# A change to a kernel

A Trainium2 kernel in Tile. Each change is traced through the code before it is run; then its result is given, and at the end why.

## The inputs

From the reference program:

~~~python
D_MODEL = 1024
BATCH = 1
SEQ = 1024
DEPTH = 1
DEC_BATCH = 8
DEC_SEQ = 4
PAST_LEN = 8192
PAGE_SIZE = 128
HEAD_DIM = 64
N_HEADS = D_MODEL // 128
N_KV_HEADS = 2
Q_GROUP = N_HEADS // N_KV_HEADS
WINDOW = 128
ATTN_WIDTH = N_HEADS * HEAD_DIM
KV_WIDTH = N_KV_HEADS * HEAD_DIM
SSM_WIDTH = D_MODEL // 2
GROUP_CH = 16
SSM_GROUPS = SSM_WIDTH // GROUP_CH
SSM_STATE = 64
D_FF = 4 * D_MODEL
IN_COLS = ATTN_WIDTH + 2 * KV_WIDTH + SSM_WIDTH + 2 * D_MODEL
EPS = 1e-6
DT_MIN = 0.001
DT_MAX = 0.1
NEG_INF = -1e30
kernel_name = "gated_s5_swa_sink_hybrid_step"
_drawn_inputs = setup_inputs
def setup_inputs(seed: int = 0) -> dict:
    key = jax.random.key(seed)
    ks = jax.random.split(key, 32)
    f32 = jnp.float32
    nrm = lambda k, shape, s: jax.random.normal(k, shape, f32) * s
    rows = min(WINDOW, PAST_LEN)
    L, G, P, GC = DEPTH, SSM_GROUPS, SSM_STATE, GROUP_CH
    n_idx = jnp.arange(P, dtype=f32)
    return {
        'x_prompt': nrm(ks[0], (BATCH, SEQ, D_MODEL), 1.0),
        'x_sample': nrm(ks[1], (DEC_BATCH, DEC_SEQ, D_MODEL), 1.0),
        'cache_k': nrm(ks[2], (L, DEC_BATCH, rows, N_KV_HEADS, HEAD_DIM), 1.0),
        'cache_v': nrm(ks[3], (L, DEC_BATCH, rows, N_KV_HEADS, HEAD_DIM), 1.0),
        'state_ssm_re': nrm(ks[4], (L, DEC_BATCH, G, P), 0.5),
        'state_ssm_im': nrm(ks[5], (L, DEC_BATCH, G, P), 0.5),
        'norm1_g': 1.0 + nrm(ks[6], (L, D_MODEL), 0.02),
        'w_in': nrm(ks[7], (L, D_MODEL, IN_COLS), D_MODEL ** -0.5),
        'b_gate': nrm(ks[8], (L, 2 * D_MODEL), 0.01),
        'q_norm_g': 1.0 + nrm(ks[9], (L, HEAD_DIM), 0.02),
        'k_norm_g': 1.0 + nrm(ks[10], (L, HEAD_DIM), 0.02),
        'attn_sinks': nrm(ks[11], (L, N_HEADS), 0.5),
        'lam_re': -0.5 + nrm(ks[12], (L, G, P), 0.01),
        'lam_im': math.pi * n_idx + nrm(ks[13], (L, G, P), 0.01),
        'log_step': jax.random.uniform(ks[14], (L, G), f32, math.log(DT_MIN), math.log(DT_MAX)),
        'b_re': nrm(ks[15], (L, G, P, GC), (2 * GC) ** -0.5),
        'b_im': nrm(ks[16], (L, G, P, GC), (2 * GC) ** -0.5),
        'c_re': nrm(ks[17], (L, G, GC, P), P ** -0.5),
        'c_im': nrm(ks[18], (L, G, GC, P), P ** -0.5),
        'd_skip': nrm(ks[19], (L, SSM_WIDTH), 1.0),
        'w_glu': nrm(ks[20], (L, SSM_WIDTH, SSM_WIDTH), SSM_WIDTH ** -0.5),
        'b_glu': nrm(ks[21], (L, SSM_WIDTH), 0.01),
        'w_attn_o': nrm(ks[22], (L, ATTN_WIDTH, D_MODEL), ATTN_WIDTH ** -0.5),
        'w_ssm_o': nrm(ks[23], (L, SSM_WIDTH, D_MODEL), SSM_WIDTH ** -0.5),
        'w_out': nrm(ks[24], (L, D_MODEL, D_MODEL), D_MODEL ** -0.5),
        'norm2_g': 1.0 + nrm(ks[25], (L, D_MODEL), 0.02),
        'w_up': nrm(ks[26], (L, D_MODEL, D_FF), D_MODEL ** -0.5),
        'w_down': nrm(ks[27], (L, D_FF, D_MODEL), D_FF ** -0.5),
    }
def setup_inputs(seed=0):
    import zlib
    import numpy as np
    out = dict(_drawn_inputs(seed))
    spreads = {}
    factors = {'b_gate': 27.57,
     'q_norm_g': 8.0,
     'attn_sinks': 26.107,
     'lam_re': 16.419,
     'b_glu': 58.028,
     'norm2_g': 3.163}
    for name, (base, spread) in spreads.items():
        noise = np.random.default_rng([zlib.crc32(name.encode()), seed]).standard_normal(out[name].shape)
        drawn = base * np.exp(spread * noise) if base else spread * noise
        out[name] = __import__('jax').numpy.asarray(drawn.astype(out[name].dtype))
    for name, factor in factors.items():
        out[name] = (out[name] * factor).astype(out[name].dtype)
    return out
~~~

## The kernel

This version passes the check below. Parts that the changes do not touch are left out, as marked.

~~~python
import math
from contextlib import ExitStack
import numpy as np
import concourse.bacc as bacc
import concourse.bass as bass
import concourse.tile as tile
from concourse import bass_utils, mybir
from concourse._compat import with_exitstack
F32 = mybir.dt.float32
F32R = mybir.dt.float32r
I32 = mybir.dt.int32
AF = mybir.ActivationFunctionType
ALU = mybir.AluOpType
PSUM = bass.MemoryType.PSUM
DRAM = bass.MemoryType.DRAM
D = 1024
SEQ = 1024
NB = 8
NS = 4
T = SEQ + NB * NS
CH = T // 3
HD = 64
WIN = 128
EPS = 1e-6
NH = 8
NG = 32
P = 128
NGATE0 = 12
NTM = 1
U_IN, U_GLU, U_O, U_OUT, U_END = 0, 26, 28, 36, 44
TH = T // 2
TQ = TH // 2
F_UP, F_DN, F_END = 0, 16, 32
PP = {}
# ... lines 35 to 40 left out
PPW = _o
CP = {}
# ... lines 43 to 48 left out
CPW = _o
@with_exitstack
def trunk_kernel(ctx, tc, xt, wts, wff, pp_d, cp_d, g1_d, abias, sbias, ckt, cvr, ck_tail, cv_tail,
# ... lines 52 to 54 left out
    V = nc.vector
    A = nc.scalar
    G = nc.gpsimd
    chunks = [slice(c * CH, (c + 1) * CH) for c in range(3)]
    cpool = ctx.enter_context(tc.tile_pool(name="cpool", bufs=1))
    apool = ctx.enter_context(tc.tile_pool(name="apool", bufs=1))
    tpool = ctx.enter_context(tc.tile_pool(name="tpool", bufs=3))
    wpool = ctx.enter_context(tc.tile_pool(name="wpool", bufs=2))
    dpool = ctx.enter_context(tc.tile_pool(name="dpool", bufs=1, space=DRAM))
    def newT(name):
        return tpool.tile([P, T], F32, tag="T", name=name)
    def newT2(name, dt=F32):
        return tpool.tile([P, T], dt, tag="T2", name=name)
    g1 = cpool.tile([P, 8], F32, name="g1")
    nc.sync.dma_start(g1, g1_d)
    last = [None]
    def pin(d, after=True):
        if after and last[0]:
            tc.add_manual_dep(
                d.ins, last[0],
                mybir.DependencyInfo(mybir.DependencyClass.NoSync, mybir.DependencyReason.DATA),
                reason="load order",
            )
        last[0] = d.ins.name
    def open_unit(u):
        raw = wpool.tile([P, 1024], F32, tag="wraw", name=f"wraw{u}")
        whi = wpool.tile([P, 1024], F32R, tag="whi", name=f"whi{u}")
        wlo = wpool.tile([P, 1024], F32R, tag="wlo", name=f"wlo{u}")
        return (u, raw), whi, wlo
    def load_part(w, a, b, chain=True):
        (u, raw), whi, wlo = w
        s = slice(a, b)
        pin(nc.sync.dma_start(raw[:, s], wts[u, :, s]), chain)
        A.copy(whi[:, s], raw[:, s])
        V.tensor_sub(wlo[:, s], raw[:, s], whi[:, s].bitcast(F32))
    def load_unit(u, ahead=3000):
        w = open_unit(u)
        with tc.high_priority(offset=ahead):
            load_part(w, 0, 1024, not ahead)
        return w[1:]
    def blk(w, i):
        return (w[0][:, i * P : (i + 1) * P], w[1][:, i * P : (i + 1) * P])
    def mm3(out, b, a, s, first, last):
        (wh, wl), (ah, al) = b, a
        mm_(out, wh, ah[:, s], start=first, stop=False)
        mm_(out, wh, al[:, s], start=False, stop=False)
        mm_(out, wl, ah[:, s], start=False, stop=last)
    def gemm_k(blocks, acts, ps):
        n = len(blocks)
        for i in range(n):
            for c in range(3):
                mm3(ps[c][:, :CH], blocks[i], acts[i], chunks[c], i == 0, i == n - 1)
    def gemm_c(blocks, acts, ps, c):
        n = len(blocks)
        for i in range(n):
            mm3(ps[:, :CH], blocks[i], acts[i], chunks[c], i == 0, i == n - 1)
    def rsqrt(pool, a, shape, tag):
        yi = pool.tile(shape, I32, tag="rs_i", name=f"{tag}_i")
        y = pool.tile(shape, F32, tag="rs_y", name=f"{tag}_y")
        t = pool.tile(shape, F32, tag="rs_t", name=f"{tag}_t")
        V.tensor_scalar(yi, a.bitcast(I32), 1, None, ALU.logical_shift_right)
        V.tensor_scalar(yi, yi, -1.0, 1597463007.0, ALU.mult, ALU.add)
        for it in range(3):
            src = yi.bitcast(F32) if it == 0 else y
            V.tensor_mul(t, src, src)
            V.scalar_tensor_tensor(t, t, -0.5, a, ALU.mult, ALU.mult)
            V.scalar_tensor_tensor(y, t, 1.5, src, ALU.add, ALU.mult)
        return y
    def token_rsqrt_bcast(pool, new_ps, acc, diag, r, name):
        ss = new_ps(f"{name}_ss")
        for b in range(9):
            n = P if b < 8 else T - 1024
            mm_(ss[:n, b : b + 1], acc[:, b * P : b * P + n], C("onesd"), start=True, stop=True)
        a = pool.tile([P, 9], F32, tag="rs_a", name=f"{name}_a")
        V.memset(a, 1.0)
        V.tensor_scalar(a[:, 0:8], ss[:, 0:8], EPS, None, ALU.add)
        V.tensor_scalar(a[:32, 8:9], ss[:32, 8:9], EPS, None, ALU.add)
        y = rsqrt(pool, a, [P, 9], name)
        yh = pool.tile([P, 9], F32R, tag="rs_yh", name=f"{name}_yh")
        yl = pool.tile([P, 9], F32, tag="rs_yl", name=f"{name}_yl")
        V.tensor_copy(yh, y)
        V.tensor_sub(yl, y, yh.bitcast(F32))
        for d, v in zip(diag, (yh.bitcast(F32), yl)):
            V.tensor_mul(
                d[:, 0:SEQ].rearrange("p (b t) -> p b t", t=P),
                ident.unsqueeze(1).to_broadcast([P, 8, P]), v[:, 0:8].unsqueeze(2).to_broadcast([P, 8, P]),
            )
            V.tensor_scalar(d[:, SEQ:], ident[:, 0:32], v[:, 8:9], None, ALU.mult)
        for c in range(3):
            pb = new_ps(f"{name}_pb")
            for i, d in enumerate(diag):
                mm_(pb[:, :CH], ones1, d[:, chunks[c]], start=(i == 0), stop=(i == 1))
            A.copy(r[:, chunks[c]], pb[:, :CH])
    u_d = dpool.tile([4, P, T], F32, name="u_d")
    y_d = dpool.tile([4, P, T], F32, name="y_d")
    g_d = dpool.tile([16, P, T], F32, name="g_d")
    hi8 = apool.tile([P, 8, T], F32R, tag="Ahi", name="x_hi")
    lo8 = apool.tile([P, 8, T], F32R, tag="Alo", name="x_lo")
    xacts = [(hi8[:, k, :], lo8[:, k, :]) for k in range(8)]
    x2_d = dpool.tile([8, P, T], F32, name="x2_d")
    h_d = dpool.tile([7, P, 16, TH], F32, name="h_d")
    psx = ctx.enter_context(ExitStack())
    pp1 = psx.enter_context(tc.tile_pool(name="ps", bufs=3, space=PSUM))
    with ExitStack() as ph1:
        def mmt(name):
            return pp1.tile([P, 512], F32, tag="mm", name=name)
        def msa(name):
            return pp1.tile([P, 512], F32, tag="sa", bufs=2, name=name)
        def msb(name):
            return pp1.tile([P, 512], F32, tag="sb", bufs=2, name=name)
        def msc(name):
            return pp1.tile([P, 512], F32, tag="sc", bufs=1, name=name)
        phs = ExitStack()
        sp = phs.enter_context(tc.tile_pool(name="ssm", bufs=1))
# ... lines 169 to 185 left out
        w2 = (
            (U_IN + 2, sp.tile([P, 1152], F32, tag="ut", bufs=2, name="wraw2")[:, :1024]),
            sp.tile([P, 1024], F32R, tag="wint", bufs=2, name="whi2"),
            sp.tile([P, 1024], F32R, tag="wint", bufs=2, name="wlo2"),
# ... lines 190 to 192 left out
        def sum_squares(acc, acc2):
            for k, xr in enumerate(xrs):
                if k in (1, 3, 5):
                    G.tensor_mul(acc2 if k == 1 else xr, xr, xr)
                    if k > 1:
                        G.tensor_add(acc2, acc2, xr)
                else:
                    A.activation(xr if k else acc, xr, AF.Square)
                    if k:
                        V.tensor_add(acc, acc, xr)
            V.tensor_add(acc, acc, acc2)
        cp = cpool.tile([P, CPW], F32, name="cp")
        pin(nc.sync.dma_start(cp, cp_d))
        def C(n, a=0, b=None):
            lo, hi = CP[n]
            return cp[:, lo + a : (hi if b is None else lo + b)]
        ident = C("ident")
        ones1 = cpool.tile([P, P], F32R, name="ones1")
        V.tensor_scalar(ones1, ident, 0.0, 1.0, ALU.mult, ALU.add)
        def evac_r(ps, dst, c):
            with tc.high_priority(offset=3000):
                V.tensor_mul(dst[:, chunks[c]], ps[:, :CH], r1[:, chunks[c]])
        def z_tile(m, dst):
            w = load_unit(U_IN + m)
            for c in range(3):
                ps = mmt(f"z{m}_{c}")
                gemm_c([blk(w, k) for k in range(8)], xacts, ps, c)
                evac_r(ps, dst, c)
        bh = cpool.tile([P, 20], F32, name="bh")
        def gate_tile(m):
            gs = newT2(f"gs{m}")
            z_tile(10 + m, gs)
            A.activation(gs, gs, AF.Tanh, bias=bh[:, m : m + 1], scale=0.5)
            nc.sync.dma_start(g_d[m], gs)
        with phs:
            ppt = sp.tile([P, PPW], F32, name="ppt")
            pin(nc.sync.dma_start(ppt, pp_d))
            def Q(n):
                lo, hi = PP[n]
                return ppt[:, lo:hi]
            _sc = [0]
            def small(shape):
                _sc[0] += 1
                return sp.tile(shape, F32, name=f"s{_sc[0]}")
            acc = sp.tile([P, 1152], F32, tag="wt2", name="ssq1")[:, :T]
            acc2 = sp.tile([P, 8, 136], F32, tag="yb", name="ssq1b").rearrange("p a b -> p (a b)")[:, :T]
            diag1 = [newT2(f"diag1{i}", F32R) for i in range(2)]
            sum_squares(acc, acc2)
            def by_time(ap, c=None):
                if c is None:
                    return ap[:, 0:SEQ].rearrange("p (j i) -> p j i", i=8)
                nt = CH if c < 2 else SEQ - 2 * CH
                return ap[:, c * CH : c * CH + nt].rearrange("p (j i) -> p j i", i=8)
# ... lines 246 to 273 left out
            W = 48
# ... lines 275 to 285 left out
            MAGIC = 12582912.0
# ... lines 287 to 290 left out
            def reduce2pi(a, n):
                V.tensor_scalar(n, a, 1.0 / (2 * math.pi), MAGIC, ALU.mult, ALU.add)
                V.tensor_scalar(n, n, -MAGIC, None, ALU.add)
                for cc in (c1, c2, c3):
                    V.scalar_tensor_tensor(a, n, -cc, a, ALU.mult, ALU.add)
# ... lines 296 to 325 left out
            scr = sp.tile([P, 1152], F32, tag="wt2", name="scr")
# ... lines 327 to 330 left out
            def cmul(E, t12, outr, outi, ar, ai, br, bi):
                n, w = outr.shape[1], outr.shape[2]
                t1, t2 = [x[:, :n, :w] for x in t12]
                E.tensor_mul(t1, ar, br)
                E.tensor_mul(t2, ai, bi)
                E.tensor_sub(outr, t1, t2)
                E.tensor_mul(t1, ar, bi)
                E.tensor_mul(t2, ai, br)
                E.tensor_add(outi, t1, t2)
            def powers(E, t12, xr_, xi_, w, steps):
                for base, n in steps:
                    o = slice(base + 1, base + 1 + n)
                    cmul(E, t12, xr_[:, o, :], xi_[:, o, :], xr_[:, 1 : 1 + n, :], xi_[:, 1 : 1 + n, :],
                         xr_[:, base : base + 1, :].to_broadcast([P, n, w]),
                         xi_[:, base : base + 1, :].to_broadcast([P, n, w]))
# ... lines 346 to 362 left out
            pt_ = sp.tile([P, 4, P], F32, tag="ta", name="pt_")
# ... lines 364 to 392 left out
            def bcg(ap, g0, ng, n):
                return ap[:, g0 : g0 + ng].unsqueeze(2).to_broadcast([P, ng, n])
            def b3(n):
                return Q(n).rearrange("p (g c) -> p g c", c=16)
# ... lines 397 to 407 left out
            tms = [sp.tile([P, 8, P], F32, name=f"tm{i}") for i in range(NTM)]
# ... lines 409 to 411 left out
            hsi_t = small([P, 16, 8])
            def pw(x, w0, n):
                return x.rearrange("p l g -> p g l")[:, w0 : w0 + n, :]
            def u_store(q, un, scaled):
                if not scaled:
                    unv = un[:, 0:SEQ].rearrange("p (i j) -> p j i", i=8)
                    with tc.high_priority(offset=3000):
                        V.tensor_mul(unv, unv, by_time(r1))
                        V.tensor_mul(un[:, SEQ:], un[:, SEQ:], r1[:, SEQ:])
                nc.sync.dma_start(u_d[q], un)
            def stage0(q):
                ut = sp.tile([P, 8, 144], F32, tag="ut", bufs=2, name=f"ut{q}")
# ... lines 424 to 434 left out
            def stage1(q):
                p0 = 4 * q
                wint = sp.tile([P, 4, 2, P], F32, tag="wint", bufs=2, name=f"wint{q}")
                sh = [P, 4, 8, 16]
                flat = "p a b c -> p (a b c)"
                wri = sp.tile([P, 2, 4, 8, 16], F32, tag="wri", name=f"wri{q}")
                wr, wi = wri[:, 0], wri[:, 1]
                wt = sp.tile(sh, F32, tag="wt", name=f"wt{q}")
# ... lines 443 to 461 left out
                ctab = sp.tile([P, 4, P], F32, tag="ctab", bufs=2, name=f"ctab{q}")
                stab = sp.tile([P, 4, P], F32, tag="stab", bufs=2, name=f"stab{q}")
                ta = sp.tile([P, 4, P], F32, tag="ta", name=f"ta{q}")
                sh = [P, 4, 8, 16]
                def v4(t):
                    return t.rearrange("p g (a b) -> p g a b", a=8)
# ... lines 468 to 478 left out
                wout = sp.tile([P, 8, 9, 16], F32, tag="wout", name=f"wout{q}")
                wt2f = sp.tile([P, 1152], F32, tag="wt2", name=f"wt2{q}")
# ... lines 481 to 488 left out
                krt = sp.tile([P, 2, 4, 8, 16], F32, tag="wri", name=f"krep{q}")
                krep = krt.rearrange("p a b c d -> p (a b) (c d)")[:16]
                dm = sp.tile([16, 8, 16], F32, tag="dm", name=f"dm{q}")
# ... lines 492 to 504 left out
            def stage2(q, ut, s1o):
                wint, ctab, stab, wout, tm = s1o
                p0 = 4 * q
                gr = sp.tile([P, 4, P], F32, tag="gr", name=f"gr{q}")
                gi = sp.tile([P, 4, P], F32, tag="gi", name=f"gi{q}")
                ga = sp.tile([P, 4, P], F32, tag="ga", name=f"ga{q}")
                gb = sp.tile([P, 4, P], F32, tag="gb", name=f"gb{q}")
# ... lines 512 to 536 left out
                ht = sp.tile([P, 8, 137], F32, tag="ht", bufs=1, name=f"ht{q}")
                G.tensor_copy(ht[:, :, 0:8], Q("s1").rearrange("p (g b) -> p g b", b=8)[:, 8 * q : 8 * q + 8, :])
# ... lines 539 to 548 left out
            def stage3(q, ut, s1o, ht):
                wint, ctab, stab, wout, tm = s1o
                yb = sp.tile([P, 8, 136], F32, tag="yb", name=f"yb{q}")
                yqt = sp.tile([P, 1152], F32, tag="wt2", name=f"yq{q}")
# ... lines 553 to 579 left out
            def u_full(q):
                ps = []
                for c in range(3):
                    ps.append((mmt, mmt, msb)[c](f"u{q}_{c}"))
                    gemm_c([blk(w01[q], k) for k in range(8)], xacts, ps[c], c)
                u_store(q, u_tile(q, ps, True), True)
# ... lines 586 to 611 left out
        ap_ = qp.enter_context(tc.tile_pool(name="attn", bufs=1))
        q4 = ap_.tile([P, 4, T], F32, name="q4")
        kt = ap_.tile([P, T], F32, name="kt")
# ... lines 615 to 617 left out
        ab = ap_.tile([P, NH, 256], F32, name="ab")
        nc.sync.dma_start(ab, abias)
        rqh = ap_.tile([10, T], F32R, name="rqh")
        rql = ap_.tile([10, T], F32R, name="rql")
        selr = ap_.tile([10, 5 * P], F32R, name="selr")
        A.copy(selr, C("sel")[:10, :])
        bonr = ap_.tile([P, 18], F32R, name="bonr")
        A.copy(bonr, C("bones"))
        pqs = [msa("qkss0"), msa("qkss1"), msc("qkss2")]
        for t_ in (4, 0, 1, 2, 3):
            z = kt if t_ == 4 else q4[:, t_, :]
            sq = newT(f"qsq{t_}")
            sqh = ap_.tile([P, 2048], F32R, tag="st", bufs=2, name=f"qsh{t_}")[:, :T]
# ... lines 631 to 638 left out
        qrow = ap_.tile([10, T], F32, name="qrow")
# ... lines 640 to 645 left out
        qa = ap_.tile([P, 90], F32, name="qa")
# ... lines 647 to 660 left out
        qg8 = ap_.tile([P, 1], F32, name="qg8")
# ... lines 662 to 675 left out
        vtok = ap_.tile([P, 8, P], F32, name="vtok")
        vnew = ap_.tile([32, P], F32, name="vnew")
# ... lines 678 to 687 left out
        def sink_terms(mx, sk, n, name):
            nm = ap_.tile([P, n], F32, tag=f"nm{n}", bufs=2, name=f"nm{name}")
            V.tensor_scalar(nm, mx, -1.0, None, ALU.mult)
            es = ap_.tile([P, n], F32, tag=f"es{n}", bufs=2, name=f"es{name}")
            V.tensor_add(es, sk, nm)
            A.activation(es, es, AF.Exp)
            return nm, es
        def attn_scores(b):
# ... lines 696 to 698 left out
            st = ap_.tile([P, NH, 256], F32, tag="st", bufs=2, name=f"st{b}")
            mx = ap_.tile([P, NH], F32, tag="mx", bufs=2, name=f"mx{b}")
            ss = ap_.tile([P, NH], F32, tag="ss", bufs=2, name=f"ss{b}")
# ... lines 702 to 721 left out
        def attn_out(b, nk, st, ss, es):
# ... lines 723 to 727 left out
            for h in range(2):
                for kb in range(nk // P):
# ... lines 730 to 733 left out
                    ptt = ap_.tile([P, 512], F32, tag="ptt", bufs=4, name=f"ptt{b}{h}{kb}")
# ... lines 735 to 750 left out
        vc = ap_.tile([P, NB, P], F32, name="vc")
        nc.sync.dma_start(vc, cvr)
        qs = ap_.tile([P, 4, 32], F32, name="qs")
        V.tensor_copy(qs, q4[:, :, SEQ:])
        po = msc("pos")
        for h in range(2):
            hs_ = slice(64 * h, 64 * h + 64)
            sb = ap_.tile([P, T], F32, tag="sb", name=f"sb{h}")
            nc.sync.dma_start(sb, sbias[h])
            sst = newT(f"sst{h}")
            mx = ap_.tile([P, 3], F32, tag="smx", bufs=2, name=f"smx{h}")
# ... lines 762 to 771 left out
            ss = ap_.tile([P, 1], F32, tag="sss", bufs=2, name=f"sss{h}")
# ... lines 773 to 776 left out
            ptb = ap_.tile([P, 9, P], F32, tag="ptb", name=f"ptb{h}")
# ... lines 778 to 795 left out
        ahi = apool.tile([P, 8, T], F32R, tag="Ahi", name="a_hi")
        alo = apool.tile([P, 8, T], F32R, tag="Alo", name="a_lo")
        sacts = [(ahi[:, q, :], alo[:, q, :]) for q in range(4)]
        aacts = [(ahi[:, 4 + q, :], alo[:, 4 + q, :]) for q in range(4)]
        def split(hi, lo, src):
            A.copy(hi, src)
            V.tensor_sub(lo, src, hi.bitcast(F32))
        def nat(ap):
            return ap[:, 0:SEQ].rearrange("p (j i) -> p j i", i=8)
        def perm(ap):
            return ap[:, 0:SEQ].rearrange("p (i j) -> p j i", i=8)
# ... lines 807 to 830 left out
    with ExitStack() as ph2:
        accp = ph2.enter_context(tc.tile_pool(name="accp", bufs=1))
        _mi = [0]
        def mmt2(name):
            i = _mi[0]
            _mi[0] += 1
            tag, n = (("mm", 3), ("sa", 2), ("mm", 3), ("sb", 2), ("mm", 3), ("sa", 2), ("sb", 2))[i % 7]
            return pp1.tile([P, 512], F32, tag=tag, bufs=n, name=name)
        def mst2(name):
            return pp1.tile([P, 512], F32, tag="sc", bufs=1, name=name)
        x2s = []
        with ExitStack() as phs:
            mxp = phs.enter_context(tc.tile_pool(name="mix", bufs=1))
            mhi = mxp.tile([P, 8, T], F32R, name="m_hi")
            mlo = mxp.tile([P, 8, T], F32R, name="m_lo")
            def ssm_o(m, w, early=False):
                ts_ = newT2(f"ts{m}")
                nc.sync.dma_start(ts_, g_d[8 + m])
                for c in range(3):
                    ps = pp1.tile([P, 512], F32, tag="mm", name=f"so{m}_{c}") if early else mmt2(f"so{m}_{c}")
                    gemm_c([blk(w, (m % 2) * 4 + k) for k in range(4)], sacts, ps, c)
                    V.scalar_tensor_tensor(ts_[:, chunks[c]], ts_[:, chunks[c]], 1.0, ps[:, :CH],
                                           ALU.add, ALU.mult)
                return ts_
            def attn_o(m, w, ts_):
                ta = newT(f"ta{m}")
                nc.sync.dma_start(ta, g_d[m])
                for c in range(3):
                    s = chunks[c]
                    ps = mmt2(f"ao{m}_{c}")
                    gemm_c([blk(w, (m % 2) * 4 + k) for k in range(4)], aacts, ps, c)
                    V.scalar_tensor_tensor(ta[:, s], ta[:, s], 1.0, ps[:, :CH], ALU.add, ALU.mult)
                    V.scalar_tensor_tensor(ta[:, s], ts_[:, s], 0.25, ta[:, s], ALU.mult, ALU.add)
                    A.activation(mhi[:, m, s], ta[:, s], AF.Copy, scale=0.5)
                    V.scalar_tensor_tensor(mlo[:, m, s], ta[:, s], 0.5, mhi[:, m, s].bitcast(F32),
                                           ALU.mult, ALU.subtract)
            def o_unit(mp, part):
                return load_unit(U_O + 2 * mp + part)
            w = o_unit(0, 0)
# ... lines 870 to 888 left out
            sa_hi = apool.tile([P, 4, 4, TH], F32R, tag="Ahi", name="slot_hi")
            sa_lo = apool.tile([P, 4, 4, TH], F32R, tag="Alo", name="slot_lo")
            sacc = newT2("ssq2")
            for m in range(8):
                w = load_unit(U_OUT + m)
                x2 = accp.tile([P, T], F32, tag=f"a{m}", name=f"x2_{m}") if m < 4 else (
                    newT if m < 7 else newT2)(f"x2_{m}")
                nc.sync.dma_start(x2, xt[m])
                g = C("g2", m, m + 1)
                sq = sacc if m == 0 else newT2(f"sq2{m}")
                pss = [mmt2(f"wo{m}_{c}") for c in range(3)]
                if m == 0:
# ... lines 901 to 910 left out
                r, j = m // 4, m % 4
                A.activation(sa_hi[:, r, j], x2[:, :TH], AF.Copy, scale=g)
                V.scalar_tensor_tensor(sa_lo[:, r, j], x2[:, :TH], g, sa_hi[:, r, j].bitcast(F32),
                                       ALU.mult, ALU.subtract)
                x2s.append(x2)
        psx.close()
        with ExitStack() as phs:
            fp_ = phs.enter_context(tc.tile_pool(name="fpool", bufs=1))
            pp2 = phs.enter_context(tc.tile_pool(name="ps2", bufs=1, space=PSUM))
            sb_ = fp_.tile([P, 3, 2, 4, TH], F32R, name="slot_b")
            slots = [(sa_hi[:, r], sa_lo[:, r]) for r in range(4)] + [(sb_[:, r, 0], sb_[:, r, 1]) for r in range(3)]
            def psd(tag, name):
                return pp2.tile([P, 2, 512], F32, tag=tag, name=name)
            def tmp(name):
                return fp_.tile([P, TH], F32, tag="tmp", bufs=7, name=name)
            _wn = [0]
            def prep(u, ahead=4000):
                with tc.high_priority(offset=ahead):
                    raw = [fp_.tile([P, TH], F32, tag="wr", bufs=8, name=f"f{u}_{i}")[:, :512] for i in range(4)]
                    for i in (2, 3, 0, 1):
                        pin(nc.sync.dma_start(raw[i], wff[u, :, i * 512 : (i + 1) * 512]))
                    a11, a12, a21, a22 = raw
                    s1, s2, s4 = [fp_.tile([P, TH], F32, tag="wr", bufs=8, name=f"f{u}_s{i}")[:, :512] for i in range(3)]
                    G.tensor_add(s1, a21, a22)
                    G.tensor_add(s2, s1, a11)
                    G.tensor_add(a21, a11, a21)
                    G.tensor_add(s4, s2, a12)
                    out = []
                    for i, x in enumerate((a11, a12, s2, a21, s1, s4, a22)):
                        tag = ("whi", "wlo", "wraw")[_wn[0] % 3]
                        _wn[0] += 1
                        w = wpool.tile([P, 2, 512], F32R, tag=tag, name=f"fw{u}_{i}")
                        A.copy(w[:, 0], x)
                        V.tensor_sub(w[:, 1], x, w[:, 0].bitcast(F32))
                        out.append(w)
                return out
            def product(ps, w, r, start):
                ah, al = slots[r]
                for j in range(4):
                    wh, wl = [w[:, i, j * P : (j + 1) * P] for i in range(2)]
                    for c in range(2):
                        s = slice(c * TQ, (c + 1) * TQ)
                        o = ps[:, c, :TQ]
                        k = dict(skip_group_check=not start)
                        mm_(o, wh, ah[:, j, s], start=start and j == 0, stop=False, **k)
                        mm_(o, wh, al[:, j, s], start=False, stop=False, **k)
                        mm_(o, wl, ah[:, j, s], start=False, stop=j == 3, **k)
            def pv(ps):
                return ps[:, :, :TQ]
            def hv(ap):
                return ap.rearrange("p (c t) -> p c t", c=2)
            def halves(t):
                return hv(t[:, :TH]), hv(t[:, TH:])
            w0 = prep(F_UP, 1000)
            g2n = cpool.tile([P, 8], F32, name="g2n")
            V.tensor_scalar(g2n, C("g2"), -1.0, None, ALU.mult)
            tt = [[None] * 4 for _ in range(7)]
            def fill(r, j, src, scale=None):
                hi, lo = slots[r][0][:, j], slots[r][1][:, j]
                if scale is None:
                    A.copy(hi, src)
                    V.tensor_sub(lo, src, hi.bitcast(F32))
                else:
                    A.activation(hi, src, AF.Copy, scale=scale)
                    V.scalar_tensor_tensor(lo, src, scale, hi.bitcast(F32), ALU.mult, ALU.subtract)
            for j in range(4):
                xa, xb = x2s[j], x2s[4 + j]
                ga, gb = C("g2", j, j + 1), C("g2", 4 + j, 5 + j)
                gan = g2n[:, j : j + 1]
                b22, t1, t2, t3, t4 = [tmp(f"t{j}_{i}") for i in range(5)]
                A.activation(b22, xb[:, TH:], AF.Copy, scale=gb)
                V.tensor_add(t1, xa[:, :TH], xa[:, TH:])
                V.scalar_tensor_tensor(t2, t1, gan, b22, ALU.mult, ALU.add)
                fill(2, j, t2)
                V.scalar_tensor_tensor(t3, xa[:, TH:], gan, b22, ALU.mult, ALU.add)
                fill(3, j, t3)
                fill(4, j, t1, ga)
                fill(5, j, b22)
                V.scalar_tensor_tensor(t4, xb[:, :TH], gb, t2, ALU.mult, ALU.add)
                fill(6, j, t4)
            r2 = newT2("r2")
            dg = [accp.tile([P, T], F32R, tag=f"a{i}", name=f"diag2{i}") for i in range(2)]
            def up(p, w):
                A_, B_, C_, D_ = [psd(t, f"{t}{p}") for t in "ABCD"]
                h0, h1 = newT(f"h{p}_0"), newT2(f"h{p}_1")
                c11, c12 = halves(h0)
                c21, c22 = halves(h1)
                p1, u2, u4 = [tmp(f"u{p}_{i}") for i in range(3)]
                product(A_, w[0], 0, True)
                A.copy(hv(p1), pv(A_))
                product(B_, w[1], 1, True)
                V.tensor_add(c11, hv(p1), pv(B_))
                product(A_, w[2], 2, False)
                A.copy(hv(u2), pv(A_))
                product(C_, w[3], 3, True)
                product(A_, w[4], 4, False)
                with tc.high_priority(offset=8000):
                    A.copy(hv(u4), pv(A_))
                    V.tensor_sub(c22, hv(u4), pv(C_))
                product(D_, w[5], 5, True)
                V.tensor_sub(c12, pv(D_), hv(u4))
                product(C_, w[6], 6, False)
                V.tensor_sub(c21, pv(C_), hv(u2))
                for h in (h0, h1):
                    V.scalar_tensor_tensor(h, h, 0.0, r2, ALU.max, ALU.mult)
                    A.activation(h, h, AF.Square)
                t1, t2, t3, t4 = [tmp(f"ht{p}_{i}") for i in range(4)]
                b11, b12, b21, b22 = h0[:, :TH], h0[:, TH:], h1[:, :TH], h1[:, TH:]
                G.tensor_add(t1, b11, b12)
                G.tensor_sub(t2, b22, t1)
                G.tensor_sub(t3, b22, b12)
                G.tensor_add(t4, t2, b21)
                for r, x in enumerate((b11, b21, t2, t3, t1, b22, t4)):
                    nc.sync.dma_start(h_d[r, :, p, :], x)
            token_rsqrt_bcast(cpool, lambda n: psd("D", n)[:, 0, :], sacc, dg, r2, "n2")
            for p in range(16):
                up(p, w0 if p == 0 else prep(F_UP + p))
            accs = []
            for m in range(8):
                a = (newT, newT, newT, newT2)[m](f"y{m}") if m < 4 else accp.tile(
                    [P, T], F32, tag=f"a{m - 4}", name=f"y{m}")
                nc.sync.dma_start(a, x2_d[m])
                accs.append(a)
            def load_group(g):
                with tc.high_priority(offset=500):
                    for r in range(7):
                        hi, lo = slots[r]
                        nc.sync.dma_start(lo.bitcast(F32), h_d[r, :, 4 * g : 4 * g + 4, :])
                        for j in (0, 2):
                            s = slice(j, j + 2)
                            A.copy(hi[:, s], lo[:, s].bitcast(F32))
                            V.tensor_sub(lo[:, s], lo[:, s].bitcast(F32), hi[:, s].bitcast(F32))
            def down(g, mp, w):
                n = f"{g}_{mp}"
                A_, B_, C_, D_ = [psd(t, f"{t}d{n}") for t in "ABCD"]
                c11, c12 = halves(accs[2 * mp])
                c21, c22 = halves(accs[2 * mp + 1])
                def ev(c, ps, op):
                    with tc.high_priority(offset=8000):
                        V.tensor_tensor(c, c, pv(ps), op)
                product(A_, w[0], 0, True)
                ev(c11, A_, ALU.add)
                product(B_, w[1], 1, True)
                ev(c11, B_, ALU.add)
                product(A_, w[2], 2, False)
                ev(c21, A_, ALU.subtract)
                product(C_, w[3], 3, True)
                ev(c22, C_, ALU.subtract)
                product(A_, w[4], 4, False)
                ev(c12, A_, ALU.subtract)
                ev(c22, A_, ALU.add)
                product(D_, w[5], 5, True)
                ev(c12, D_, ALU.add)
                product(C_, w[6], 6, False)
                ev(c21, C_, ALU.add)
                if g == 3:
                    nc.sync.dma_start(yt[2 * mp], accs[2 * mp])
                    nc.sync.dma_start(yt[2 * mp + 1, :, TH:], accs[2 * mp + 1][:, TH:])
                    nc.sync.dma_start(yt[2 * mp + 1, :, :TH], accs[2 * mp + 1][:, :TH])
            for g in range(4):
                load_group(g)
                for mp in range(4):
                    down(g, mp, prep(F_DN + 4 * g + mp))
def _token_major_to_feature(xp, xs):
    a = xp.reshape(SEQ, D)
    b = xs.reshape(NB, NS, D).transpose(1, 0, 2).reshape(NB * NS, D)
    return np.ascontiguousarray(np.concatenate([a, b], 0).T).reshape(8, P, T)
def _tiles(w, kt):
    k, n = w.shape
    return w.reshape(kt, P, n // P, P).transpose(2, 1, 0, 3)
def _head_order():
    idx = []
    for m in range(4):
        for h in (m, m + 4):
            idx.extend(range(h * HD, h * HD + HD))
    return np.array(idx)
# ... lines 1087 to 1099 left out
def _pack_ssm(lam_re, lam_im, log_step, b_re, b_im, c_re, c_im, d_skip, s_re, s_im):
    pp = np.zeros((P, PPW), np.float32)
    def put(n, a):
        lo, hi = PP[n]
        pp[:, lo:hi] = np.asarray(a).reshape(P, hi - lo)
    def two(a, b):
        return np.concatenate([a, b], 0)
    def pair(x):
        return x.reshape(64, 16, 2, -1).transpose(2, 0, 1, 3).reshape(P, -1)
    def dup_pair(x):
        return np.concatenate([two(x, x), pair(x)], 1)
# ... lines 1111 to 1122 left out
    put("dsk", np.tile(d_skip.reshape(NG, 16).T, (8, 1)))
    put("eye16", np.tile(np.eye(16, dtype=np.float32), (8, 1)))
# ... lines 1125 to 1129 left out
def _pack_consts(g2, qg, kg, b_gate, b_glu, sinks):
    cp = np.zeros((P, CPW), np.float32)
    def put(n, a):
        lo, hi = CP[n]
        cp[:, lo:hi] = np.asarray(a).reshape(P, hi - lo)
# ... lines 1135 to 1146 left out
    put("qg", np.tile(qg, 2))
    put("kg", np.tile(kg, 2))
# ... lines 1149 to 1153 left out
def _bias_tables():
# ... lines 1155 to 1163 left out
    kb = np.concatenate([np.repeat(np.arange(NB), P), np.tile(np.arange(NB), NS)])[None, :]
    kpos = np.concatenate([np.tile(np.arange(P), NB), P + np.repeat(np.arange(NS), NB)])[None, :]
# ... lines 1166 to 1171 left out
def kernel(**inputs):
    a = {k: np.asarray(v) for k, v in inputs.items()}
    L = {k: v[0] for k, v in a.items() if not k.startswith("x_")}
# ... lines 1175 to 1197 left out
    aps = [
        nc.dram_tensor(f"in_{i}_dram", x.shape, mybir.dt.from_np(x.dtype), kind="ExternalInput").ap()
        for i, x in enumerate(arrays)
    ]
    outs = [
        nc.dram_tensor(f"out_{i}_dram", s, F32, kind="ExternalOutput").ap() for i, s in enumerate(out_shapes)
# ... lines 1204 to 1209 left out
    yt, kp, vp, hp, kc, vc, kn, vn, hsr, hsi = [np.asarray(r[f"out_{i}_dram"]) for i in range(len(out_shapes))]
# ... lines 1211 to 1213 left out
    def cache(c, n):
        n = n.T.reshape(NS, NB, 2, HD).transpose(1, 0, 2, 3)
        return np.concatenate([c.reshape(NB, WIN - NS, 2, HD), n], 1)[None]
# ... lines 1217 to 1226 left out
~~~

## The check

Each version is built for the chip and then run in the instruction-level simulator with its race detector on. The run must end, and the outputs must be finite and agree with the reference within bounds. A version can fail by a data race, a semaphore race, a deadlock, NaN or inf, wrong values, a read of memory that it has not written, or a refusal by the build. The simulator fills memory that was never written with NaN and refuses most reads of bytes that still belong to an earlier tile. Tile gives a tile its slot at its first write; tiles of one tag take their slots in the order in which the code first writes them, while other ready work may be reordered; a deadlock over slots is found when the kernel is built. The race detector takes semaphore waits and drains, with what follows from them, as order. Queue order serves between TensorE's matmuls and transposes, except in the row-tile case below; on another engine it does not order a compute instruction's write after an earlier compute instruction's read, whatever the distance. It also counts as data races, when nothing orders them, two engines on one PSUM bank and 32-partition quadrant, reads included; two matmuls from different row tiles of one tiling mode into one bank and quadrant; and two Pool instructions in which different Q7 cores both read or both write the same 16 partitions, the cores being counted from each operand's start partition. A wait on an engine's compute instruction covers its earlier compute instructions. Most reads of SBUF or PSUM bytes last written under another tensor's name are refused, padding included.

## Change 1, to the kernel above

~~~diff
--- before.py
+++ after.py
@@ -839,6 +839,32 @@
         def mst2(name):
             return pp1.tile([P, 512], F32, tag="sc", bufs=1, name=name)
         x2s = []
+        fwp = ph2.enter_context(tc.tile_pool(name="fwp", bufs=1))
+        _wn = [0]
+        def prep_sums(u, ahead=4000):
+            with tc.high_priority(offset=ahead):
+                raw = [fwp.tile([P, 512], F32, tag="wr", bufs=7, name=f"f{u}_{i}") for i in range(4)]
+                for i in (2, 3, 0, 1):
+                    pin(nc.sync.dma_start(raw[i], wff[u, :, i * 512 : (i + 1) * 512]))
+                a11, a12, a21, a22 = raw
+                s1, s2, s4 = [fwp.tile([P, 512], F32, tag="wr", bufs=7, name=f"f{u}_s{i}") for i in range(3)]
+                G.tensor_add(s1, a21, a22)
+                G.tensor_add(a21, a11, a21)
+                G.tensor_add(s2, s1, a11)
+                G.tensor_add(s4, s2, a12)
+            return u, (a11, a21, a12, s2, a22, s4, s1)
+        def prep_split(us, tags, ahead=4000):
+            u, xs = us
+            out = []
+            with tc.high_priority(offset=ahead):
+                for i, x in enumerate(xs):
+                    tag = tags[_wn[0] % len(tags)]
+                    _wn[0] += 1
+                    w = (accp if tag[0] == "a" else wpool).tile([P, 2, 512], F32R, tag=tag, name=f"fw{u}_{i}")
+                    A.copy(w[:, 0], x)
+                    V.tensor_sub(w[:, 1], x, w[:, 0].bitcast(F32))
+                    out.append(w)
+            return out
         with ExitStack() as phs:
             mxp = phs.enter_context(tc.tile_pool(name="mix", bufs=1))
             mhi = mxp.tile([P, 8, T], F32R, name="m_hi")
@@ -908,11 +934,13 @@
                     if m:
                         G.tensor_add(sacc[:, s], sacc[:, s], sq[:, s])
                 nc.sync.dma_start(x2_d[m], x2)
-                r, j = m // 4, m % 4
+                r, j = 2 * (m // 4), m % 4
                 A.activation(sa_hi[:, r, j], x2[:, :TH], AF.Copy, scale=g)
                 V.scalar_tensor_tensor(sa_lo[:, r, j], x2[:, :TH], g, sa_hi[:, r, j].bitcast(F32),
                                        ALU.mult, ALU.subtract)
                 x2s.append(x2)
+                if m == 5:
+                    w0 = prep_sums(F_UP, 1500)
         psx.close()
         with ExitStack() as phs:
             fp_ = phs.enter_context(tc.tile_pool(name="fpool", bufs=1))
@@ -921,29 +949,8 @@
             slots = [(sa_hi[:, r], sa_lo[:, r]) for r in range(4)] + [(sb_[:, r, 0], sb_[:, r, 1]) for r in range(3)]
             def psd(tag, name):
                 return pp2.tile([P, 2, 512], F32, tag=tag, name=name)
-            def tmp(name):
-                return fp_.tile([P, TH], F32, tag="tmp", bufs=7, name=name)
-            _wn = [0]
-            def prep(u, ahead=4000):
-                with tc.high_priority(offset=ahead):
-                    raw = [fp_.tile([P, TH], F32, tag="wr", bufs=8, name=f"f{u}_{i}")[:, :512] for i in range(4)]
-                    for i in (2, 3, 0, 1):
-                        pin(nc.sync.dma_start(raw[i], wff[u, :, i * 512 : (i + 1) * 512]))
-                    a11, a12, a21, a22 = raw
-                    s1, s2, s4 = [fp_.tile([P, TH], F32, tag="wr", bufs=8, name=f"f{u}_s{i}")[:, :512] for i in range(3)]
-                    G.tensor_add(s1, a21, a22)
-                    G.tensor_add(s2, s1, a11)
-                    G.tensor_add(a21, a11, a21)
-                    G.tensor_add(s4, s2, a12)
-                    out = []
-                    for i, x in enumerate((a11, a12, s2, a21, s1, s4, a22)):
-                        tag = ("whi", "wlo", "wraw")[_wn[0] % 3]
-                        _wn[0] += 1
-                        w = wpool.tile([P, 2, 512], F32R, tag=tag, name=f"fw{u}_{i}")
-                        A.copy(w[:, 0], x)
-                        V.tensor_sub(w[:, 1], x, w[:, 0].bitcast(F32))
-                        out.append(w)
-                return out
+            def tmp(i, name):
+                return fp_.tile([P, 2, TH], F32, tag=f"tm{i}", name=name)
             def product(ps, w, r, start):
                 ah, al = slots[r]
                 for j in range(4):
@@ -961,10 +968,12 @@
                 return ap.rearrange("p (c t) -> p c t", c=2)
             def halves(t):
                 return hv(t[:, :TH]), hv(t[:, TH:])
-            w0 = prep(F_UP, 1000)
+            W3 = ("whi", "wlo", "wraw")
+            W5 = ("whi", "wlo", "wraw", "a0", "a1", "whi", "wlo", "wraw", "a2", "a3")
+            w0 = prep_split(w0, W3, 1000)
+            _wn[0] = 0
             g2n = cpool.tile([P, 8], F32, name="g2n")
             V.tensor_scalar(g2n, C("g2"), -1.0, None, ALU.mult)
-            tt = [[None] * 4 for _ in range(7)]
             def fill(r, j, src, scale=None):
                 hi, lo = slots[r][0][:, j], slots[r][1][:, j]
                 if scale is None:
@@ -977,100 +986,113 @@
                 xa, xb = x2s[j], x2s[4 + j]
                 ga, gb = C("g2", j, j + 1), C("g2", 4 + j, 5 + j)
                 gan = g2n[:, j : j + 1]
-                b22, t1, t2, t3, t4 = [tmp(f"t{j}_{i}") for i in range(5)]
+                q1, q2, q3 = [tmp(i, f"t{j}_{i}") for i in range(3)]
+                b22, t1, t2, t3, t4 = q1[:, 0], q1[:, 1], q2[:, 0], q2[:, 1], q3[:, 0]
                 A.activation(b22, xb[:, TH:], AF.Copy, scale=gb)
-                V.tensor_add(t1, xa[:, :TH], xa[:, TH:])
+                V.scalar_tensor_tensor(t3, xa[:, TH:], gan, b22, ALU.mult, ALU.add)
+                fill(1, j, t3)
+                G.tensor_add(t1, xa[:, :TH], xa[:, TH:])
                 V.scalar_tensor_tensor(t2, t1, gan, b22, ALU.mult, ALU.add)
-                fill(2, j, t2)
-                V.scalar_tensor_tensor(t3, xa[:, TH:], gan, b22, ALU.mult, ALU.add)
-                fill(3, j, t3)
-                fill(4, j, t1, ga)
+                fill(3, j, t2)
+                V.scalar_tensor_tensor(t4, xb[:, :TH], gb, t2, ALU.mult, ALU.add)
+                fill(4, j, t4)
                 fill(5, j, b22)
-                V.scalar_tensor_tensor(t4, xb[:, :TH], gb, t2, ALU.mult, ALU.add)
-                fill(6, j, t4)
+                fill(6, j, t1, ga)
             r2 = newT2("r2")
             dg = [accp.tile([P, T], F32R, tag=f"a{i}", name=f"diag2{i}") for i in range(2)]
+            def banks(i, n):
+                x, y = ("A", "B") if i % 2 == 0 else ("B", "A")
+                return [psd(t, f"{t}{n}") for t in (x, y, "C", "D")]
             def up(p, w):
-                A_, B_, C_, D_ = [psd(t, f"{t}{p}") for t in "ABCD"]
+                X, Y, Cb, Db = banks(p, f"u{p}")
                 h0, h1 = newT(f"h{p}_0"), newT2(f"h{p}_1")
                 c11, c12 = halves(h0)
                 c21, c22 = halves(h1)
-                p1, u2, u4 = [tmp(f"u{p}_{i}") for i in range(3)]
-                product(A_, w[0], 0, True)
-                A.copy(hv(p1), pv(A_))
-                product(B_, w[1], 1, True)
-                V.tensor_add(c11, hv(p1), pv(B_))
-                product(A_, w[2], 2, False)
-                A.copy(hv(u2), pv(A_))
-                product(C_, w[3], 3, True)
-                product(A_, w[4], 4, False)
-                with tc.high_priority(offset=8000):
-                    A.copy(hv(u4), pv(A_))
-                    V.tensor_sub(c22, hv(u4), pv(C_))
-                product(D_, w[5], 5, True)
-                V.tensor_sub(c12, pv(D_), hv(u4))
-                product(C_, w[6], 6, False)
-                V.tensor_sub(c21, pv(C_), hv(u2))
+                qa, qb = tmp(0, f"ua{p}"), tmp(1, f"ub{p}")
+                p1, u2, u4, c1 = [hv(x) for x in (qa[:, 0], qa[:, 1], qb[:, 0], qb[:, 1])]
+                def out(f, *a):
+                    with tc.high_priority(offset=8000):
+                        f(*a)
+                product(X, w[0], 0, True)
+                out(A.copy, p1, pv(X))
+                product(Cb, w[1], 1, True)
+                out(A.copy, c1, pv(Cb))
+                product(Y, w[2], 2, True)
+                out(V.tensor_add, c11, p1, pv(Y))
+                product(X, w[3], 3, False)
+                out(A.copy, u2, pv(X))
+                product(Cb, w[4], 4, False)
+                out(V.tensor_sub, c21, pv(Cb), u2)
+                product(Db, w[5], 5, True)
+                product(X, w[6], 6, False)
+                out(A.copy, u4, pv(X))
+                out(V.tensor_sub, c22, pv(X), c1)
+                out(V.tensor_sub, c12, pv(Db), u4)
                 for h in (h0, h1):
                     V.scalar_tensor_tensor(h, h, 0.0, r2, ALU.max, ALU.mult)
                     A.activation(h, h, AF.Square)
-                t1, t2, t3, t4 = [tmp(f"ht{p}_{i}") for i in range(4)]
+                qc, qd = tmp(2, f"hc{p}"), tmp(3, f"hd{p}")
+                t1, t3, t2, t4 = qc[:, 0], qc[:, 1], qd[:, 0], qd[:, 1]
                 b11, b12, b21, b22 = h0[:, :TH], h0[:, TH:], h1[:, :TH], h1[:, TH:]
                 G.tensor_add(t1, b11, b12)
+                G.tensor_sub(t3, b22, b12)
                 G.tensor_sub(t2, b22, t1)
-                G.tensor_sub(t3, b22, b12)
                 G.tensor_add(t4, t2, b21)
-                for r, x in enumerate((b11, b21, t2, t3, t1, b22, t4)):
+                for r, x in enumerate((b11, t3, b21, t2, t4, b22, t1)):
                     nc.sync.dma_start(h_d[r, :, p, :], x)
             token_rsqrt_bcast(cpool, lambda n: psd("D", n)[:, 0, :], sacc, dg, r2, "n2")
             for p in range(16):
-                up(p, w0 if p == 0 else prep(F_UP + p))
+                up(p, w0 if p == 0 else prep_split(prep_sums(F_UP + p), W5))
             accs = []
             for m in range(8):
                 a = (newT, newT, newT, newT2)[m](f"y{m}") if m < 4 else accp.tile(
                     [P, T], F32, tag=f"a{m - 4}", name=f"y{m}")
                 nc.sync.dma_start(a, x2_d[m])
                 accs.append(a)
+            _sn = [0]
             def load_group(g):
-                with tc.high_priority(offset=500):
+                with tc.high_priority(offset=1500):
                     for r in range(7):
                         hi, lo = slots[r]
-                        nc.sync.dma_start(lo.bitcast(F32), h_d[r, :, 4 * g : 4 * g + 4, :])
                         for j in (0, 2):
                             s = slice(j, j + 2)
-                            A.copy(hi[:, s], lo[:, s].bitcast(F32))
-                            V.tensor_sub(lo[:, s], lo[:, s].bitcast(F32), hi[:, s].bitcast(F32))
+                            i = _sn[0] % 6
+                            _sn[0] += 1
+                            st = tmp(i, f"st{g}_{r}{j}") if i < 4 else newT2(f"st{g}_{r}{j}").rearrange(
+                                "p (a t) -> p a t", a=2)
+                            nc.sync.dma_start(st, h_d[r, :, 4 * g + j : 4 * g + j + 2, :])
+                            A.copy(hi[:, s], st)
+                            V.tensor_sub(lo[:, s], st, hi[:, s].bitcast(F32))
             def down(g, mp, w):
-                n = f"{g}_{mp}"
-                A_, B_, C_, D_ = [psd(t, f"{t}d{n}") for t in "ABCD"]
+                X, Y, Cb, Db = banks(mp, f"d{g}_{mp}")
                 c11, c12 = halves(accs[2 * mp])
                 c21, c22 = halves(accs[2 * mp + 1])
                 def ev(c, ps, op):
                     with tc.high_priority(offset=8000):
                         V.tensor_tensor(c, c, pv(ps), op)
-                product(A_, w[0], 0, True)
-                ev(c11, A_, ALU.add)
-                product(B_, w[1], 1, True)
-                ev(c11, B_, ALU.add)
-                product(A_, w[2], 2, False)
-                ev(c21, A_, ALU.subtract)
-                product(C_, w[3], 3, True)
-                ev(c22, C_, ALU.subtract)
-                product(A_, w[4], 4, False)
-                ev(c12, A_, ALU.subtract)
-                ev(c22, A_, ALU.add)
-                product(D_, w[5], 5, True)
-                ev(c12, D_, ALU.add)
-                product(C_, w[6], 6, False)
-                ev(c21, C_, ALU.add)
+                product(X, w[0], 0, True)
+                ev(c11, X, ALU.add)
+                product(Cb, w[1], 1, True)
+                ev(c22, Cb, ALU.subtract)
+                product(Y, w[2], 2, True)
+                ev(c11, Y, ALU.add)
+                product(X, w[3], 3, False)
+                ev(c21, X, ALU.subtract)
+                product(Cb, w[4], 4, False)
+                ev(c21, Cb, ALU.add)
+                product(Db, w[5], 5, True)
+                ev(c12, Db, ALU.add)
+                product(X, w[6], 6, False)
+                ev(c22, X, ALU.add)
+                ev(c12, X, ALU.subtract)
                 if g == 3:
-                    nc.sync.dma_start(yt[2 * mp], accs[2 * mp])
-                    nc.sync.dma_start(yt[2 * mp + 1, :, TH:], accs[2 * mp + 1][:, TH:])
-                    nc.sync.dma_start(yt[2 * mp + 1, :, :TH], accs[2 * mp + 1][:, :TH])
+                    for m, h in ((0, 0), (1, 0), (1, 1), (0, 1)):
+                        s = slice(h * TH, (h + 1) * TH)
+                        nc.sync.dma_start(yt[2 * mp + m, :, s], accs[2 * mp + m][:, s])
             for g in range(4):
                 load_group(g)
                 for mp in range(4):
-                    down(g, mp, prep(F_DN + 4 * g + mp))
+                    down(g, mp, prep_split(prep_sums(F_DN + 4 * g + mp), W3))
 def _token_major_to_feature(xp, xs):
     a = xp.reshape(SEQ, D)
     b = xs.reshape(NB, NS, D).transpose(1, 0, 2).reshape(NB * NS, D)
~~~

### Trace

1. The diff, hunk by hunk.
 - Hunk 1 opens pool `fwp` in `ph2` (tag `wr`, 7 slots of [P,512] F32). It adds `prep_sums` (4 DMAs, 4 Pool adds) and `prep_split` (ScalarE copy, VectorE subtract, into `wpool` or `accp` tags).
 - Hunk 2 sets `r = 2 * (m // 4)`, so the first half of the input scaled by `g` goes to slots 0 and 2, and calls `prep_sums(F_UP, 1500)` at m == 5.
 - Hunk 3 drops `prep` and the 7-slot `tmp`. The new `tmp(i, name)` uses tags `tm0`..`tm3`, one [P,2,TH] slot each.
 - Hunk 4 adds `W3` and `W5`, splits unit 0 with `W3`, and resets `_wn`.
 - Hunk 5 renumbers the fills, alternates PSUM tags A and B in `banks`, reorders `up`, loads groups through staging tiles, reorders `down`, and cuts the `yt` stores into four.

2. Do weights and slots still pair? `prep_sums` computes s1 = a21+a22, a21 = a11+a21, s2 = s1+a11, s4 = s2+a12. The old code had s2 before the a21 update, but s2 reads only s1 and a11, so the values match. The old pairs were a11·b11, a12·b21, s2·t2, a21·t3, s1·t1, s4·b22, a22·t4. The new tuple `(a11, a21, a12, s2, a22, s4, s1)` meets slots b11, t3, b21, t2, t4, b22, t1. For the input, m=0..3 fill slot 0 and m=4..7 fill slot 2; `fill(1, j, t3)`, `fill(3, j, t2)`, `fill(4, j, t4)`, `fill(5, j, b22)` and `fill(6, j, t1, ga)` give the rest. For the second stage the list `(b11, t3, b21, t2, t4, b22, t1)` is the same order. All seven pairs agree.

3. Algebra of `up`. X = a11·b11 is copied to p1; Y = a12·b21; c11 = p1+Y. X then adds s2·t2 and is copied to u2. Cb = a21·t3 is copied to c1 before Cb adds a22·t4; c21 = Cb−u2. X adds s1·t1, giving u4; c22 = X−c1, c12 = Db−u4. The old code had c22 = u4−(a21·t3), c12 = D−u4, c21 = C−u2, the same. In `down`, c11 takes +X and +Y, c22 takes −Cb and +X(final), c21 takes −X(middle) and +Cb(final), c12 takes +Db and −X(final). The old signs match line for line.

4. PSUM. `psd` tiles are [P,2,512] F32, two 2 KiB banks each; four tags make 8 banks. `start and j == 0` sets first_mm once per bank for X, Y, Cb and Db. The Trainium skill's PSUM page says first_mm clears bits over the whole bank, so a second open group there would be harmed; here each c has its own bank and only one group is open per bank. X's second and third products use `False`, so they add to written columns 0..263. Each operation takes at most one PSUM tensor: `V.tensor_sub, c22, pv(X), c1` has c1 in SBUF. Could `A.copy, u4, pv(X)` meet that VectorE read in the same bank? They are accesses to one tile by two engines, and Tile serializes same-bank pairs within a tensor, so a wait stands between them.

5. PSUM rotation. For p=0, X is tag A and Y is B; for p=1, X is B. X of p=1 waits for B's c11 read of p=0; Y of p=1 waits for A's u4 and c22 reads. Tag D first serves `n2_ss` and three `n2_pb` tiles, then Db of p=0, in code order. Every awaited read depends only on earlier products, so no cycle forms; p=15 repeats the odd case.

6. SBUF space. Mix phase: m_hi + m_lo = 2·8·1056·4 = 67584, plus `fwp` 7·2048 = 14336, total 81920. FFN phase: `slot_b` 3·2·4·528·4 = 50688, `tm0`..`tm3` 4·4224 = 16896, `fwp` 14336, total 81920. Before, the FFN phase held 50688 + 8·2112 + 7·2112 = 82368. Both phases are below that earlier peak, with the outer pools unchanged: [P,2,512] is 4096 bytes, inside the 4224-byte `a` tags and equal to the `wpool` slots. Tiles that lines 870 to 888 might add to `mix` are not visible; no printed line shows any.

7. Slots of `wr`. Unit 0 takes all 7 at m=5. Unit 1's first raw DMA waits until a unit-0 tile is split. The unit-0 split under `W3` is whi, wlo, wraw, whi, wlo, wraw, whi; the third whi needs `w[0]` consumed by `product(X, w[0], 0, True)` in `up(0)`. Does that product need anything from unit 1? It reads only w[0], slot 0 and tag A, so it goes ahead; then s1 of unit 0 is split and unit 1's last sum gets its slot. In `down`, 7 tiles again meet 6 slots, and the seventh waits for the first product of the same call. That chain ends too.

8. Slots of `W5`. There are ten: whi, wlo and wraw twice each, a0 to a3 once. Unit 1 takes indices 0..6, unit 2 takes 7..13, so its index 10 reuses the first's whi after product 0 of `up(1)`. Middle: tile n waits for tile n−10, always in the current or previous unit and consumed in list order. Last: 15·7 = 105 tiles, then y4..y7 take a0..a3 after their final weight reads. At the front, tag a0 goes x2_0, `diag20`, then unit 1's fourth tile. The diagonals are written in `token_rsqrt_bcast`, before the loop in code, and released by its matmuls, which need nothing from `up(1)`.

9. Tags T2 and `tm`. During `up`, r2 keeps one T2 slot and h{p}_1 alternates over two; h2_1 waits for h0_1's Pool reads and DMAs, all earlier. In the down phase y3 keeps one T2 slot, and staging indices 4 and 5 use the remaining two. Of 14 stagings in group 0, indices run 0..5,0..5,0,1; group 1 starts at 2. `tm` tags have one slot, so a later staging waits for its own predecessor's copy and subtract; for g=1 those wait for the products of `down(0,3)`, which want nothing from group 1. Would packing `p1` with `u2`, or `u4` with `c1`, make a tile wait on itself? The first write of ua{p+1} waits for c11 and c21 of p, and that of ub{p+1} for c22 and c12 of p; all are earlier.

10. Initialized bytes. q1 gets b22 then t1 before fills 5 and 6; t3 and t2 are written before fills 1 and 3; q3[:,1] is never written and never read. Staging DMA reads `h_d[r, :, 4g+j : 4g+j+2, :]`, j in 0 and 2, covering p=0..15 that all sixteen `up` calls store for r=0..6. Shapes agree at [P,2,528], T2 views included since 2·528 = 1056. The old in-place lo rewrite is gone, and the DMA no longer writes `lo`; its waits now stand on the staging tile and on the `h_d` stores, and those of the copy and the subtract on the slots' product reads.

11. Added neighbours. `G.tensor_add(t1, ...)` reads and writes SBUF only from partition 0, as do the weight sums, so each Pool core keeps its own 16 partitions. `prep_sums` DMAs at m=5 are pinned by NoSync after the U_OUT+5 load; later `load_unit` calls pin with chain False and so get no pin edge back to them. The four `yt` stores cover (0,0), (1,0), (1,1), (0,1), all quarters, after the last `ev` on each. Every new tile is written through tracked instructions, so semaphores remain generated by Tile.

12. Weighing. No printed line yields a wrong pair, an unwritten read or a slot cycle. The riskiest new access is reuse of a0..a3 for weights between the diagonals and y4..y7; it is closed by code-order first writes and by `product` consuming w[0]..w[6] in allocation order. Second is the extra 14336 bytes in the mix phase, closed by 81920 < 82368. The forecast is that the version will pass.

Verdict before the run: it passes the check (chance of passing: 84 in 100).

### Result

The version passed the check. It also gave the right result on a Trainium2 chip.

## Why change 1 passed

A near version read memory that it had not written, or went out of bounds:

~~~text
RuntimeError: Attempt to read data for sbuf tensor slot_hi_5386 (id: 412) accessed memory that's potentially conflicting with
  - a_hi_4304 (line 796, id: 350)
~~~

From that version to this one:

~~~diff
--- before.py
+++ after.py
@@ -935,5 +935,5 @@
                         G.tensor_add(sacc[:, s], sacc[:, s], sq[:, s])
                 nc.sync.dma_start(x2_d[m], x2)
-                r, j = m // 4, m % 4
+                r, j = 2 * (m // 4), m % 4
                 A.activation(sa_hi[:, r, j], x2[:, :TH], AF.Copy, scale=g)
                 V.scalar_tensor_tensor(sa_lo[:, r, j], x2[:, :TH], g, sa_hi[:, r, j].bitcast(F32),
~~~

The easiest break was the slot numbering. Products now pair `w[r]` with slot `r` in the order b11, t3, b21, t2, t4, b22, t1, so the lower-half input must land in slot 2. `r, j = 2 * (m // 4), m % 4` puts m = 0..3 in slot 0 and m = 4..7 in slot 2. `fill(1, j, t3)` and `fill(3, j, t2)` through `fill(6, j, t1, ga)` write the other five.

The near version kept `r, j = m // 4, m % 4`. There m = 4..7 went to slot 1, which `fill(1, j, t3)` also writes, and no line wrote slot 2 before `product(Y, w[2], 2, True)`. `slot_hi` shares tag `Ahi` with `a_hi`, so those bytes were still the attention activations. The message names exactly that pair: a read of `slot_hi` conflicting with `a_hi`. It does not name the reading instruction; the slot-2 product is likely. The deciding rule, that most reads of bytes last written under another tile's name are refused, comes from the check and the message.

The trace in hindsight. The forecast was right. Step 2 decided it: it found slots 0 and 2 filled by the m loop and the rest by the `fill` calls, which is where the near version broke.

Step 8 is false in "always in the current or previous unit". With seven tiles per unit, tile n−10 is never in the current unit; it lies in the previous unit or the one before that. Tile 14, in the third such unit, waits for tile 4 in the first. The wait still falls on an earlier product, so no cycle follows.

The pass settles the doubts over `W5` reuse, the one-slot `tm` tags and the space in steps 6 to 9. Step 6 could not see lines left out of the mix phase.

To carry over. When operand slots of a multi-product matrix scheme are renumbered, list for every slot the line that writes it and the product that reads it, including writers outside the renumbered `fill` block.
